# A change to a kernel

A Trainium2 kernel in Tile for eight cores. Each change is traced through the code before it is run; then its result is given, and at the end why.

## The inputs

From the reference program:

~~~python
D_MODEL = 1024
BATCH = 1
SEQ = 1024
DEPTH = 1
GRID_W = 64
CTX_LEN = 256
HEAD_DIM = 64
DIFF_HEADS = 4
DIFF_V_DIM = 2 * HEAD_DIM
GQA_HEADS = 8
GQA_KV_HEADS = 2
MIX_WIDTH = DIFF_HEADS * DIFF_V_DIM + GQA_HEADS * HEAD_DIM
IN_SIZES = (DIFF_HEADS * 2 * HEAD_DIM, DIFF_HEADS * 2 * HEAD_DIM, DIFF_HEADS * DIFF_V_DIM,
            GQA_HEADS * HEAD_DIM, GQA_KV_HEADS * HEAD_DIM, GQA_KV_HEADS * HEAD_DIM)
IN_WIDTH = sum(IN_SIZES)
ROPE_THETA = 10000.0
Q_BLOCK = 128
N_EXPERTS = 64
N_GROUPS = 8
TOPK_GROUPS = 4
TOP_K = 8
EXPERT_DIM = 256
SHARED_DIM = 256
ROUTED_SCALE = 2.5
EXPERT_BLOCK = 256
N_MOD = 6
EPS = 1e-6
kernel_name = "hybrid_diffattn_gqa_moe_dit_block"
_drawn_inputs = setup_float32
def setup_float32(seed: int = 0) -> dict:
    key = jax.random.key(0)
    ks = jax.random.split(key, 32)
    f32 = jnp.float32
    def nrm(k, shape, scale):
        return jax.random.normal(k, shape, f32) * scale
    def gain(k, shape):
        return 1.0 + 0.1 * jax.random.normal(k, shape, f32)
    L, D = DEPTH, D_MODEL
    return {
        "x": nrm(ks[0], (BATCH, SEQ, D), 1.0),
        "c": nrm(ks[1], (BATCH, D), 1.0),
        "ctx": nrm(ks[2], (BATCH, CTX_LEN, D), 1.0),
        "c_ctx": nrm(ks[3], (D,), 1.0),
        "w_mod": nrm(ks[4], (L, D, N_MOD * D), D ** -0.5),
        "b_mod": nrm(ks[5], (L, N_MOD * D), 0.02),
        "g_pre_mix": gain(ks[6], (L, D)),
        "g_post_mix": gain(ks[7], (L, D)),
        "w_in": nrm(ks[8], (L, D, IN_WIDTH), D ** -0.5),
        "q_norm_g": gain(ks[9], (L, HEAD_DIM)),
        "k_norm_g": gain(ks[10], (L, HEAD_DIM)),
        "lambda_q1": nrm(ks[11], (L, HEAD_DIM), 0.1),
        "lambda_k1": nrm(ks[12], (L, HEAD_DIM), 0.1),
        "lambda_q2": nrm(ks[13], (L, HEAD_DIM), 0.1),
        "lambda_k2": nrm(ks[14], (L, HEAD_DIM), 0.1),
        "subln_g": gain(ks[15], (L, DIFF_V_DIM)),
        "w_out": nrm(ks[16], (L, MIX_WIDTH, D), MIX_WIDTH ** -0.5),
        "g_pre_ffn": gain(ks[17], (L, D)),
        "g_post_ffn": gain(ks[18], (L, D)),
        "w_router": nrm(ks[19], (L, D, N_EXPERTS), D ** -0.5),
        "router_bias": nrm(ks[20], (L, N_EXPERTS), 0.01),
        "w_exp_gate": nrm(ks[21], (L, N_EXPERTS, D, EXPERT_DIM), D ** -0.5),
        "w_exp_up": nrm(ks[22], (L, N_EXPERTS, D, EXPERT_DIM), D ** -0.5),
        "w_exp_down": nrm(ks[23], (L, N_EXPERTS, EXPERT_DIM, D), EXPERT_DIM ** -0.5),
        "w_sh_gate": nrm(ks[24], (L, D, SHARED_DIM), D ** -0.5),
        "w_sh_up": nrm(ks[25], (L, D, SHARED_DIM), D ** -0.5),
        "w_sh_down": nrm(ks[26], (L, SHARED_DIM, D), SHARED_DIM ** -0.5),
    }
def setup_float32(seed=0):
    import zlib
    import numpy as np
    out = dict(_drawn_inputs(seed))
    spreads = {}
    factors = {}
    for name, (base, spread) in spreads.items():
        noise = np.random.default_rng([zlib.crc32(name.encode()), seed]).standard_normal(out[name].shape)
        drawn = base * np.exp(spread * noise) if base else spread * noise
        out[name] = __import__('jax').numpy.asarray(drawn.astype(out[name].dtype))
    for name, factor in factors.items():
        out[name] = (out[name] * factor).astype(out[name].dtype)
    return out
def setup_inputs():
    return {k: jnp.asarray(v).astype(jnp.bfloat16) for k, v in setup_float32(0).items()}
~~~

## The kernel

This version passes the check below. Parts that the changes do not touch are left out, as marked.

~~~python
from contextlib import ExitStack
import numpy as np
import concourse.bass as bass
from concourse import mybir
BF = mybir.dt.bfloat16
FH = mybir.dt.float16
F32 = mybir.dt.float32
I32 = mybir.dt.int32
ACT = mybir.ActivationFunctionType
ALU = mybir.AluOpType
AX = mybir.AxisListType
ET = mybir.EngineType
RG = [list(range(8))]
EPS = 1e-6
NXB = 5
NXM = 8
NXW = 3
PADROWS = 128
BOUND = 480.0
NEARLY = 3
NMID = 6
DEPTH = 3
NP = 10
def input_shard_spec():
    return {}
# ... lines 26 to 42 left out
def kernel(tc, ins, outs):
    nc = tc.nc
    out = outs[0]
    es = ExitStack()
    with es:
        _body(tc, nc, ins, out, es)
def _body(tc, nc, ins, out, es):
    PE, DVE, SC, GP, SY = nc.tensor, nc.vector, nc.scalar, nc.gpsimd, nc.sync
# ... lines 51 to 58 left out
    iop_np = np.tile(np.arange(128, dtype=np.float32)[None] + 1, (128, 1))
# ... lines 60 to 64 left out
    c32 = np.concatenate([
        tokid,
        1025.0 + p_,
        np.tile(np.arange(8, dtype=np.float32)[None] * 8, (128, 1)),
# ... lines 69 to 73 left out
    pid_d = nc.inline_tensor(np.tile(np.arange(8, dtype=np.float32)[:, None], (1, 128)), name="pidtab")
    per = es.enter_context(tc.sbuf_pool(name="per", bufs=1))
    es_a = ExitStack()
    atp = es_a.enter_context(tc.sbuf_pool(name="atp", bufs=1))
    pp = es_a.enter_context(tc.sbuf_pool(name="pp", bufs=NP))
    dr = es.enter_context(tc.tile_pool(name="dr", bufs=1, space=bass.MemoryType.DRAM))
# ... lines 80 to 91 left out
    cv = fr.tile([128, 8, 2], BF, name="cv")
    wm1 = fx.tile([128, 8, 256], BF, name="wm1")
    bm1 = fr.tile([128, 2], BF, name="bm1")
    gpre = fr.tile([128, 8], BF, name="gpre")
    c16t = fr.tile([128, 640 + 2048], FH, name="c16t")
    cbft = per.tile([128, 256], BF, name="cbft")
    c32t = per.tile([128, c32.shape[1]], F32, name="c32t")
    qkg = fr.tile([128, 2], BF, name="qkg")
    wraw = fr.tile([128, 8, 448], BF, name="wraw")
    wm2 = fr.tile([128, 8, 512], BF, name="wm2")
    bm2 = fr.tile([128, 512], BF, name="bm2")
    gvec = fr.tile([128, 3, 1024], BF, name="gvec")
    gmx = fr.tile([128, 2, 64], BF, name="gmx")
    xown = atp.tile([128, 1024], BF, name="xown")
    sublc = atp.tile([128, 1], BF, name="sublc")
    rbias = per.tile([128, 64], BF, name="rbias")
    lamv = atp.tile([128, 4, 64], BF, name="lamv")
    wout = atp.tile([128, 8, 1024], BF, name="wout")
    wrt = per.tile([128, 8, 64], BF, name="wrt")
    wshg = per.tile([128, 8, 512], BF, name="wshg")
    wshd = per.tile([128, 2, 1024], BF, name="wshd")
    ident = per.tile([128, 128], FH, name="ident")
    tri = per.tile([128, 128], FH, name="tri")
    ones = per.tile([128, 128], FH, name="ones")
    iop = per.tile([128, 128], FH, name="iop")
    SC.dma_start(out=cv[:, :, 0], in_=ins["c"].rearrange("o (p k) -> p (o k)", p=128))
    xsb = []
    xsrc = [x_t[:, 2 * i:2 * i + 2, :] for i in range(4)] + [ctx_t]
    for i in range(5):
        xsb.append(xst.tile([128, 2, 1024], BF, name="xt"))
    def ldx(i):
        SY.dma_start(out=xsb[i][:], in_=xsrc[i][:, :, :])
# ... lines 124 to 126 left out
    SY.dma_start(out=c32t[:], in_=c32_d[:, :])
    with nc.allow_non_contiguous_dma(reason="small per-partition vectors"):
        SY.dma_start(out=bm1[:], in_=bmod[:, bass.ds(pid * 256, 256)].rearrange("o (g p) -> p (o g)", p=128))
        SY.dma_start(out=gpre[:], in_=ins["g_pre_mix"].rearrange("o (k p) -> p (o k)", p=128))
# ... lines 131 to 144 left out
    hd = dr.tile([1024 + PADROWS, 1024], FH, name="hd")
    acc = dr.tile([1024 + PADROWS, 1024], BF, name="acc")
    zt = atp.tile([128, 1024], BF, name="zt")
    GP.memset(zt[:], 0.0)
    ps_es = ExitStack()
    pmm = ps_es.enter_context(tc.psum_pool(name="pmm", bufs=1))
    ssp = pmm.tile([128, 512], F32, name="m0")
# ... lines 152 to 155 left out
    def bank_of(name):
        return pools[name[0]].tile([128, 512], F32, name=name)
# ... lines 158 to 160 left out
    V = atp.tile([128, 10, 194], FH, name="V")
    GP.memset(V[:, :, 0:1], 1.0)
    GP.memset(V[:, :, 193:194], 1.0)
    sall = fr.tile([128, 5, 4], F32, name="sall")
    DVE.memset(sall[:], 0.0)
    g32 = fr.tile([128, 2], F32, name="g32")
    DVE.memset(g32[0:64, :], 1.0)
    csil = fr.tile([128, 8, 2], FH, name="csil")
    epst = per.tile([128, 4], F32, name="epst")
    DVE.memset(epst[:], EPS)
    mhalf = per.tile([128, 4], F32, name="mhalf")
    GP.memset(mhalf[:], -0.5)
    dum = fr.tile([128, 4], F32, name="dum")
# ... lines 174 to 181 left out
    m1 = fr.tile([128, 2, 2], F32, name="m1")
    m1i = DVE.tensor_tensor(out=m1[:], in0=mp[:, 0:4].rearrange("p (g v) -> p g v", g=2),
                      in1=bm1[:].unsqueeze(2).to_broadcast([128, 2, 2]), op=ALU.add)
    w0 = SY.dma_start(out=xsb[2][:], in_=xsrc[2][:, :, :])
    ldx(3)
# ... lines 187 to 199 left out
    pidf = per.tile([128, 1], F32, name="pidf")
# ... lines 201 to 222 left out
    tc.add_manual_dep(w0.ins, m1i.ins.name, mybir.DependencyInfo(mybir.DependencyClass.Sync, mybir.DependencyReason.DATA),
                      reason="the exchange goes first")
    ev1 = fr.tile([128, 8, 4], F32, name="ev1")
    with tc.collective(replica_groups=RG, shared_outs=[ev1[:]], sems=1) as cc:
        (r,) = cc.sems
        n = cc.remote_dma_broadcast_einops(ev1[:], m1[:].rearrange("p a b -> p (a b)"), remote_sem=r,
                                           repeat="R p f -> S p R f")
        cc.wait_inc(r, n, acquire=[ev1[:]])
    shv = ev1[:, 0:4, :].rearrange("p r (g v) -> p (r g) v", g=2)
    scv = ev1[:, 4:8, :].rearrange("p r (g v) -> p (r g) v", g=2)
    xnT = fr.tile([128, 8, 1280], FH, name="xnT")
    ssx = fr.tile([128, 10], F32, name="ssx")
    rsx = fr.tile([128, 10], F32, name="rsx")
    junk = fx.tile([128, 1024], BF, name="junk")
    junk2 = fx.tile([128, 1024], BF, name="junk2")
    def xsq(i, j, act):
        t = 2 * i + j
        if act:
            SC.activation(junk[:], xsb[i][:, j, :], ACT.Square, accum_out=ssx[:, t:t + 1])
        else:
            DVE.tensor_tensor_reduce(out=junk2[:], in0=xsb[i][:, j, :], in1=xsb[i][:, j, :], op0=ALU.mult, op1=ALU.add,
                                     scale=1.0, scalar=0.0, accum_out=ssx[:, t:t + 1])
    def xr(i):
        sl = slice(2 * i, 2 * i + 2)
        SC.activation(rsx[:, sl], ssx[:, sl], ACT.Sqrt, scale=1.0 / 1024, bias=epst[:, 0:1])
    def xa(i):
        xsq(i, 0, True)
        xsq(i, 1, i == 3)
        xr(i)
    def xb(i):
        xrec(i)
        xt_(xn_(i))
    def xrec(i):
        sl = slice(2 * i, 2 * i + 2)
        DVE.reciprocal(rsx[:, sl], rsx[:, sl])
    def xn_(i):
        r = []
        for j in range(2):
            t = 2 * i + j
            xn = xnp.tile([128, 1024], FH, name="xn")
            DVE.tensor_scalar(xn[:], xsb[i][:, j, :], rsx[:, t:t + 1], None, ALU.mult)
            r.append((t, xn))
        return r
    def xt_(xns):
        for t, xn in xns:
            pt = psf.tile([128, 8, 128], FH, name="pt")
            for k in range(8):
                PE.transpose(pt[:, k, :], xn[:, k * 128:(k + 1) * 128], ident[:])
            pts.append((t, pt))
    pts = []
    def xc():
        while pts:
            xc1(SC.copy if pts[0][0] % 2 else DVE.tensor_copy)
    def xc1(f):
        t, pt = pts.pop(0)
        f(xnT[:, :, t * 128:(t + 1) * 128], pt[:])
    qT = atp.tile([128, 1024], FH, name="qT")
    kT = atp.tile([128, 1280], FH, name="kT")
    Wx = fr.tile([128, 8, 448], FH, name="Wx")
    Wc = fr.tile([128, 8, 320], FH, name="Wc")
    cosg, rotg = [], []
    qkb = fr.tile([128, 4], F32, name="qkb")
    F_ = [None] * 5
    C_ = {}
    def qM(i, bank, halves=(0, 1)):
        (dst, W, c0, bias, tok0, n, which, rope, slot) = CH[i]
        if 0 in halves:
            C_[i] = dict(p=bank_of(bank))
        for h in halves:
            for k in range(4 * h, 4 * h + 4):
                PE.matmul(C_[i]["p"][:, 0:n], lhsT=W[:, k, c0:c0 + 128], rhs=xnT[:, k, tok0:tok0 + n], start=(k == 0), stop=(k == 7))
    def qf(i):
        (dst, W, c0, bias, tok0, n, which, rope, slot) = CH[i]
        f = tmp.tile([128, 512], FH, name="f")
        SC.activation(f[:, 0:n], C_[i]["p"][:, 0:n], ACT.Identity, bias=bias)
        C_[i]["f"] = f
    def sq(i):
        (dst, W, c0, bias, tok0, n, which, rope, slot) = CH[i]
        f = C_[i]["f"]
        C_[i]["sq"] = tmp.tile([128, 512], BF, name="sq")
        DVE.tensor_tensor(out=C_[i]["sq"][:, 0:n], in0=f[:, 0:n], in1=f[:, 0:n], op=ALU.mult)
    def t1(i):
        (dst, W, c0, bias, tok0, n, which, rope, slot) = CH[i]
        C_[i]["t1"] = tmp.tile([128, 512], FH, name="t1")
        GP.tensor_tensor(out=C_[i]["t1"][:, 0:n], in0=C_[i]["f"][:, 0:n], in1=cosg[which][:, tok0:tok0 + n], op=ALU.mult)
    def rp(i, bank=None):
        (dst, W, c0, bias, tok0, n, which, rope, slot) = CH[i]
        if rope:
            C_[i]["rp"] = bank_of(bank)
            PE.matmul(C_[i]["rp"][:, 0:n], lhsT=rotg[which][:], rhs=C_[i]["f"][:, 0:n], start=True, stop=True)
        for t in range(n // 128):
            PE.matmul(ssp[:, 8 * slot + 2 * t:8 * slot + 2 * t + 2], lhsT=C_[i]["sq"][:, t * 128:(t + 1) * 128], rhs=blk2,
                      start=True, stop=True)
    def sv(i):
        nt, slot = CH[i][5] // 128, CH[i][8]
        return nt, slot, ssp[:, 8 * slot:8 * slot + 2 * nt].rearrange("p (t u) -> p t u", u=2)
    def qa(i):
        nt, slot, v = sv(i)
        C_[i]["q4"] = tmp.tile([128, 4], F32, name="q4")
        SC.activation(C_[i]["q4"][:, 0:nt], v[:, :, 1], ACT.Sqrt, scale=1.0 / 64, bias=epst[:, 0:1])
    def rec(i):
        nt, slot, v = sv(i)
        C_[i]["r4"] = tmp.tile([128, 4], FH, name="r4")
        with nc.allow_low_precision("q and k are held in float16"):
            DVE.reciprocal(C_[i]["r4"][:, 0:nt], C_[i]["q4"][:, 0:nt])
        DVE.tensor_copy(sall[:, slot, 0:nt], v[:, :, 0])
    def qp(i):
        nt, slot, v = sv(i)
        q4 = tmp.tile([128, 4], F32, name="q4")
        C_[i]["r4"] = tmp.tile([128, 4], FH, name="r4")
        DVE.tensor_scalar(q4[:, 0:nt], v[:, :, 1], 1.0 / 64, EPS, ALU.mult, ALU.add)
        GP.tensor_tensor(out=C_[i]["r4"][:, 0:nt], in0=q4[:, 0:nt], in1=mhalf[:, 0:nt], op=ALU.pow)
        DVE.tensor_copy(sall[:, slot, 0:nt], v[:, :, 0])
    def t2(i):
        (dst, W, c0, bias, tok0, n, which, rope, slot) = CH[i]
        c = C_[i]
        d = dst[:, tok0:tok0 + n]
        if rope:
            t2 = tmp.tile([128, 512], FH, name="t2")
            DVE.tensor_tensor(out=t2[:, 0:n], in0=c["rp"][:, 0:n], in1=sinT[:, tok0:tok0 + n], op=ALU.mult)
            DVE.tensor_tensor(out=d, in0=c["t1"][:, 0:n], in1=t2[:, 0:n], op=ALU.add)
        else:
            DVE.tensor_scalar(d, c["f"][:, 0:n], g32[:, which:which + 1], None, ALU.mult)
    def qr(i, bank):
        F = bank_of(bank)
        for t in range(CH[i][5] // 128):
            PE.matmul(F[:, t * 128:(t + 1) * 128], lhsT=C_[i]["r4"][:, t:t + 1].to_broadcast([128, 128]), rhs=ident[:],
                      start=True, stop=True)
        C_[i]["F"] = F
    def qz(i):
        (dst, W, c0, bias, tok0, n, which, rope, slot) = CH[i]
        d = dst[:, tok0:tok0 + n]
        DVE.tensor_tensor(out=d[64:128, :], in0=d[64:128, :], in1=C_[i]["F"][64:128, 0:n], op=ALU.mult)
    def v_mm(t):
        W, off, v = (Wx, 256, 0) if t < 8 else (Wc, 128, 1)
        p = C_["v"] = bank_of("m1")
        for u in range(2):
            for k in range(8):
                PE.matmul(p[:, u * 192:(u + 1) * 192], lhsT=xnT[:, k, (t + u) * 128:(t + u + 1) * 128], rhs=W[:, k, off:off + 192],
                          start=(k == 0), stop=(k == 7))
    def v_ev(t):
        DVE.tensor_tensor(out=V[:, t:t + 2, 1:193], in0=C_["v"][:, 0:384].rearrange("p (u c) -> p u c", u=2),
                          in1=vb[:, int(t >= 8), :].unsqueeze(1).to_broadcast([128, 2, 192]), op=ALU.add)
    CH = {
# ... lines 367 to 372 left out
    def warm(n):
        w = bank_of("x0")
        for i in range(n):
            PE.matmul(w[:], lhsT=wm1[:, 0, 0:128], rhs=wm1[:, 0:2, :].rearrange("p k n -> p (k n)"), start=True, stop=True)
# ... lines 377 to 380 left out
    sc1 = fr.tile([128, 8, 2], F32, name="sc1")
    DVE.scalar_tensor_tensor(sc1[:], scv, 1.0, gpre[:].unsqueeze(2).to_broadcast([128, 8, 2]), ALU.add, ALU.mult)
    sh16 = fr.tile([128, 8, 2], FH, name="sh16")
# ... lines 384 to 410 left out
    def scale_W(eng, W, w0, r0, n, v, ks):
        for k in ks:
            if eng is GP:
                GP.tensor_scalar(W[:, k, w0:w0 + n], wraw[:, k, r0:r0 + n], sc1[:, k, v:v + 1], 0.0, ALU.mult, ALU.add)
            else:
                DVE.tensor_scalar(W[:, k, w0:w0 + n], wraw[:, k, r0:r0 + n], sc1[:, k, v:v + 1], None, ALU.mult)
    mix = atp.tile([128, 8, 128], FH, name="mix")
    mixg = atp.tile([128, 8, 64], FH, name="mixg")
    Ps, Os, at_es = {}, {}, ExitStack()
    def S(i):
        qc, kt = divmod(i, 10)
        s = pss.tile([128, 2, 512], F32, name="s")
        for u in range(2):
            PE.matmul(s[:, u, :], lhsT=kT[64 * u:64 * u + 64, kt * 128:(kt + 1) * 128],
                      rhs=qT[64 * u:64 * u + 64, qc * 512:(qc + 1) * 512], start=True, stop=True)
        Ps[i] = pp.tile([128, 2, 512], BF, name="P")
        SC.activation(Ps[i][:], s[:], ACT.Exp, scale=0.125)
    def O(i):
        qc, kt = divmod(i, 10)
        if kt == 0:
            Os[qc] = [bank_of(b)[:].rearrange("p (j c) -> p j c", j=2) for b in (("m0", "m1") if qc else ("o0", "o1"))]
        P = Ps.pop(i)
        for j in range(4):
            o = Os[qc][j // 2][:, j % 2, :]
            PE.matmul(o[:, 0:129], lhsT=P[:, 0, j * 128:(j + 1) * 128], rhs=V[:, kt, 0:129],
                      start=(kt == 0 and j % 2 == 0), stop=(kt == 9), skip_group_check=True)
            PE.matmul(o[:, 129:194], lhsT=P[:, 1, j * 128:(j + 1) * 128], rhs=V[:, kt, 129:194],
                      start=False, stop=(kt == 9), skip_group_check=True)
    def norm(qc):
        for h in range(2):
            o = Os[qc][h]
            rc = atp.tile([128, 2, 2], F32, name=f"rc{qc}{h}")
            sl = slice(4 * qc + 2 * h, 4 * qc + 2 * h + 2)
            DVE.reciprocal(rc[:, :, 0:1], o[:, :, 0:1])
            DVE.reciprocal(rc[:, :, 1:2], o[:, :, 193:194])
            DVE.tensor_tensor(out=mix[:, sl, :], in0=o[:, :, 1:129], in1=rc[:, :, 0:1].to_broadcast([128, 2, 128]), op=ALU.mult)
            DVE.tensor_tensor(out=mixg[:, sl, :], in0=o[:, :, 129:193], in1=rc[:, :, 1:2].to_broadcast([128, 2, 64]), op=ALU.mult)
# ... lines 448 to 452 left out
    for i in (1, 0):
        cg = fr.tile([128, 1024], FH, name=f"cosg{i}")
        rg = fr.tile([128, 128], FH, name=f"rotg{i}")
# ... lines 456 to 478 left out
    bvs = fr.tile([128, 4], FH, name="bvs")
# ... lines 480 to 498 left out
    vb = fr.tile([128, 2, 192], F32, name="vb")
# ... lines 500 to 516 left out
    def add_slots(pool, slots):
        for e in reversed(slots):
            wgu[e] = pool.tile([128, 8, 512], BF, name=f"wgu{e}")
            wd[e] = pool.tile([128, 2, 1024], BF, name=f"wd{e}")
    def load_expert(slot, ex):
        return [
            SY.dma_start(out=wgu[slot][:, :, 0:256], in_=weg[:, bass.ds(ex, 1)].rearrange("p e k n -> p (e k) n")),
            SY.dma_start(out=wgu[slot][:, :, 256:512], in_=weu[:, bass.ds(ex, 1)].rearrange("p e k n -> p (e k) n")),
            SY.dma_start(out=wd[slot][:], in_=wed[:, bass.ds(ex, 1)].rearrange("p e k n -> p (e k) n")),
        ]
    def after(later, earlier):
        tc.add_manual_dep(later.ins, earlier.ins.name,
                          mybir.DependencyInfo(mybir.DependencyClass.Sync, mybir.DependencyReason.DATA), reason="queue order")
    add_slots(es_l.enter_context(tc.sbuf_pool(name="late1", bufs=1, reuse_waits="tile", side="right")), range(NEARLY))
    load_expert(0, pid * 8)
    marks = per.tile([128, 4], F32, name="marks")
    def mark(c):
        return GP.memset(marks[:, c:c + 1], 0.0)
    def zero_acc(qs, first=None):
        for q in qs:
            d = SY.dma_start(out=accv[:, q, :], in_=zt[:])
            if first is not None:
                after(d, first)
# ... lines 540 to 583 left out
    m2c = fr.tile([128, 4], FH, name="m2c")
# ... lines 585 to 587 left out
    for g in range(4):
        PE.matmul(mp2[:, g * 128:(g + 1) * 128], lhsT=m2c[:, g:g + 1].to_broadcast([128, 128]), rhs=ident[:], start=True, stop=True)
    m2 = fr.tile([128, 512], FH, name="m2")
    m2i = DVE.tensor_tensor(out=m2[:], in0=mp2[:], in1=bm2[:], op=ALU.add)
    ev2 = atp.tile([128, 8, 512], FH, name="ev2")
    with tc.collective(replica_groups=RG, shared_outs=[ev2[:]], sems=1) as cc:
        (r,) = cc.sems
        n = cc.remote_dma_broadcast_einops(ev2[:], m2[:], remote_sem=r, repeat="R p f -> S p R f")
        cc.wait_inc(r, n, acquire=[ev2[:]])
    ev2v = ev2[:].rearrange("p (a b) f -> p a (b f)", a=4)
    G1 = atp.tile([128, 1024], FH, name="G1")
    S2 = atp.tile([128, 1024], FH, name="S2")
    G2 = per.tile([128, 1024], FH, name="G2")
    SH2 = ev2v[:, 1, :]
    for e in range(1, NEARLY):
        for d in load_expert(e, pid * 8 + e):
            after(d, m2i)
    SY.dma_start(out=hd[1024:, :], in_=zt[:].bitcast(FH))
    zero_acc(range(2))
    v_mm(6)
# ... lines 608 to 624 left out
    lm = atp.tile([128, 8], F32, name="lm")
    lj = atp.tile([128, 64], F32, name="lj")
    for i in range(2):
        DVE.tensor_tensor_reduce(out=lj[:], in0=lamv[:, 2 * i, :], in1=lamv[:, 2 * i + 1, :], op0=ALU.mult,
                                 op1=ALU.add, scale=1.0, scalar=0.0, accum_out=lm[:, i:i + 1])
    SC.activation(lm[:, 2:4], lm[:, 0:2], ACT.Exp)
    DVE.tensor_tensor(out=lm[:, 4:5], in0=lm[:, 2:3], in1=lm[:, 3:4], op=ALU.subtract)
    lam_init = 0.8 - 0.6
    DVE.tensor_scalar(lm[:, 5:6], lm[:, 4:5], lam_init, -1.0, ALU.add, ALU.mult)
    sub8 = atp.tile([128, 1], F32, name="sub8")
# ... lines 635 to 656 left out
    nq = fr.tile([128, 24], F32, name="nq")
    DVE.tensor_scalar(nq[:, 0:20], sall[:].rearrange("p a b -> p (a b)"), BOUND, None, ALU.is_ge)
    gm2 = fr.tile([128, 2], F32, name="gm2")
    DVE.tensor_reduce(out=gm2[:], in_=gmx[:], axis=AX.X, op=ALU.max, apply_absolute_value=True)
    DVE.tensor_tensor(out=gm2[:, 0:1], in0=gm2[:, 0:1], in1=gm2[:, 1:2], op=ALU.mult)
    DVE.tensor_scalar(nq[:, 20:21], gm2[:, 0:1], BOUND / 64.0, None, ALU.is_ge)
    bad16 = fr.tile([128, 1], FH, name="bad16")
    DVE.tensor_reduce(out=bad16[:], in_=nq[:, 0:21], axis=AX.X, op=ALU.max)
    bps = bank_of("o0")
    PE.matmul(bps[:, 0:1], lhsT=ones[:], rhs=bad16[:], start=True, stop=True)
    badi = per.tile([128, 1], I32, name="badi")
# ... lines 668 to 678 left out
    with tc.If(badv > 0):
        with ExitStack() as ea:
            pw = ea.enter_context(tc.sbuf_pool(name="slow", bufs=2, reuse_waits="tile"))
            ps1 = ea.enter_context(tc.psum_pool(name="sps", bufs=1))
            with tc.For_i(0, 8, 1) as qt:
                qs_ = pw.tile([128, 128], FH, name="qs")
                DVE.tensor_copy(qs_[:], qT[:, bass.ds(qt * 128, 128)])
                for u in range(2):
                    s = ps1.tile([128, 1280], F32, name="s")
# ... lines 688 to 690 left out
                    m = pw.tile([128, 2], F32, name="m")
                    DVE.reduce_max(m[:, 0:1], s[:], axis=AX.X)
                    DVE.tensor_scalar(m[:, 1:2], m[:, 0:1], -0.125, None, ALU.mult)
                    P = pw.tile([128, 1280], FH, name="P")
                    SC.activation(P[:], s[:], ACT.Exp, scale=0.125, bias=m[:, 1:2])
                    PT = pw.tile([128, 10, 128], FH, name="PT")
                    for h in range(2):
                        pt = ps1.tile([128, 5, 128], FH, name="pt")
# ... lines 699 to 702 left out
                    o = ps1.tile([128, 256], F32, name="o")
                    c0, w, sc, vc = (0, 128, 0, 1) if u == 0 else (129, 64, 64, 0)
                    for kt in range(10):
                        PE.matmul(o[:, 0:w + 1], lhsT=PT[:, kt, :], rhs=V[:, kt, c0:c0 + w + 1], start=(kt == 0), stop=(kt == 9))
                    DVE.reciprocal(m[:, 0:1], o[:, sc:sc + 1])
                    DVE.tensor_scalar((mixg if u else mix)[:, bass.ds(qt, 1), :].rearrange("p o f -> p (o f)"), o[:, vc:vc + w], m[:, 0:1], None, ALU.mult)
    es_mm = ExitStack()
    es_mm.enter_context(tc.manual_schedule(engines={ET.PE, ET.DVE, ET.Activation, ET.Pool, ET.SP}))
    pe_es = ExitStack()
    wk = pe_es.enter_context(tc.sbuf_pool(name="wk", bufs=1, reuse_waits="tile"))
    pb_es = ExitStack()
    psb = pb_es.enter_context(tc.psum_pool(name="psb", bufs=1))
    psa_es = ExitStack()
    ps = psa_es.enter_context(tc.psum_pool(name="ps2", bufs=1))
    st = per.tile([128, 24], F32, name="st")
    bank = psb.tile([128, 512], F32, name="tabbank")
    def warm(n):
        for _ in range(n):
            PE.matmul(bank[:], lhsT=identb, rhs=wshg[:, 0, :], start=True, stop=True)
    warm(1)
    SC.activation(st[:, 20:21], bank[:, 0:1], ACT.Sqrt, scale=0.0, bias=epst[:, 0:1])
    bank = psb.tile([128, 512], F32, name="tabbank")
    warm(5)
    mixall = atp.tile([128, 8, 128], FH, name="mixall")
    mixgall = atp.tile([128, 8, 64], FH, name="mixgall")
    with tc.collective(replica_groups=RG, shared_outs=[mixall[:], mixgall[:]], sems=1) as cc:
        (r,) = cc.sems
        n = cc.remote_dma_broadcast_einops(mixall[:], mix[:], remote_sem=r, rearrange="R p S f -> S p R f")
        n += cc.remote_dma_broadcast_einops(mixgall[:], mixg[:], remote_sem=r, rearrange="R p S f -> S p R f")
        mixed_out = mark(0)
        cc.wait_inc(r, n, acquire=[mixall[:], mixgall[:]])
    mv = mixall[:].rearrange("p (h u) f -> p h u f", u=2)
    pt = ps.tile([128, 8, 128], FH, name="ptm")
    mixT = wk.tile([128, 8, 128], FH, name="mixT")
    for k in range(4, 8):
        PE.transpose(pt[:, k, :], mixgall[:, 2 * k - 8:2 * k - 6, :].rearrange("p a b -> p (a b)"), ident[:])
    dd = wk.tile([128, 4, 128], F32, name="dd")
    for h in (0, 2):
        ddi = DVE.scalar_tensor_tensor(dd[:, h:h + 2, :], mv[:, h:h + 2, 1, :], lm[:, 5:6], mv[:, h:h + 2, 0, :], ALU.mult, ALU.add)
    queue = []
    for e in range(NEARLY, NMID):
        for d in load_expert(e, pid * 8 + e):
            after(d, mixed_out)
    sqj = wk.tile([128, 512], BF, name="sqj")
    for h in range(2):
        SC.activation(sqj[:, 0:128], dd[:, h, :], ACT.Square, accum_out=st[:, h:h + 1])
        DVE.tensor_tensor_reduce(out=sqj[:, 128:256], in0=dd[:, 2 + h, :], in1=dd[:, 2 + h, :], op0=ALU.mult, op1=ALU.add,
                                 scale=1.0, scalar=0.0, accum_out=st[:, 2 + h:3 + h])
    SC.activation(st[:, 4:8], st[:, 0:4], ACT.Sqrt, scale=1.0 / 128, bias=epst[:, 0:1])
    SC.copy(mixT[:, 4:8, :], pt[:, 4:8, :])
    DVE.reciprocal(st[:, 4:8], st[:, 4:8])
    hf = [slice(0, 512), slice(512, 1024)]
    ao = [ps.tile([128, 512], F32, name=f"ao{h}") for h in range(2)]
    warm(4)
    mixed = wk.tile([128, 4, 128], FH, name="mixed")
    ptd = ps.tile([128, 4, 128], FH, name="ptn")
    for h in range(2):
        for k in range(4, 8):
            PE.matmul(ao[h][:], lhsT=mixT[:, k, :], rhs=wout[:, k, hf[h]], start=(k == 4), stop=False)
        if h == 0:
            for g in range(4):
                DVE.tensor_scalar(mixed[:, g, :], dd[:, g, :], st[:, 4 + g:5 + g], None, ALU.mult)
                PE.transpose(ptd[:, g, :], mixed[:, g, :], ident[:])
            DVE.tensor_copy(mixT[:, 0:4, :], ptd[:])
    aG = wk.tile([128, 1024], F32, name="aG")
    x1 = per.tile([128, 1024], F32, name="x1")
    x1S = aG
    h2 = wk.tile([128, 1024], FH, name="h2")
    for h in range(2):
        for k in range(4):
            PE.matmul(ao[h][:], lhsT=mixT[:, k, :], rhs=woutd[:, k, hf[h]], start=False, stop=(k == 3))
        SC.activation(sqj[:], ao[h][:], ACT.Square, accum_out=st[:, 8 + h:9 + h])
        DVE.tensor_tensor(out=aG[:, hf[h]], in0=ao[h][:], in1=G1[:, hf[h]], op=ALU.mult)
    def rstd(c):
        DVE.tensor_tensor(out=st[:, c:c + 1], in0=st[:, c:c + 1], in1=st[:, c + 1:c + 2], op=ALU.add)
        SC.activation(st[:, c + 1:c + 2], st[:, c:c + 1], ACT.Sqrt, scale=1.0 / 1024, bias=epst[:, 0:1])
        DVE.reciprocal(st[:, c + 2:c + 3], st[:, c + 1:c + 2])
        return st[:, c + 2:c + 3]
    r1 = rstd(8)
    warm(20)
    for h in range(2):
        DVE.scalar_tensor_tensor(x1[:, hf[h]], aG[:, hf[h]], r1, xown[:, hf[h]], ALU.mult, ALU.add)
        SC.activation(sqj[:], x1[:, hf[h]], ACT.Square, accum_out=st[:, 11 + h:12 + h])
    DVE.tensor_tensor(out=x1S[:, hf[0]], in0=x1[:, hf[0]], in1=S2[:, hf[0]], op=ALU.mult)
    DVE.tensor_tensor(out=st[:, 11:12], in0=st[:, 11:12], in1=st[:, 12:13], op=ALU.add)
    SC.activation(st[:, 12:13], st[:, 11:12], ACT.Sqrt, scale=1.0 / 1024, bias=epst[:, 0:1])
    SC.activation(st[:, 21:22], epst[:, 0:1], ACT.Sigmoid)
    DVE.tensor_tensor(out=x1S[:, hf[1]], in0=x1[:, hf[1]], in1=S2[:, hf[1]], op=ALU.mult)
    r2 = st[:, 13:14]
    DVE.reciprocal(r2, st[:, 12:13])
    h2T = mixT
    pt2 = [ps.tile([128, 4, 128], FH, name=n) for n in ("ptm", "ptn")]
    for h in range(2):
        DVE.scalar_tensor_tensor(h2[:, hf[h]], x1S[:, hf[h]], r2, SH2[:, hf[h]], ALU.mult, ALU.add)
        for k in range(4):
            PE.transpose(pt2[h][:, k, :], h2[:, (4 * h + k) * 128:(4 * h + k + 1) * 128], ident[:])
    with tc.collective(replica_groups=RG, shared_outs=[hd[0:1024, :]], sems=1) as cc:
        (r,) = cc.sems
        n = cc.remote_dma_broadcast_einops(hd[0:1024, :], h2[:], remote_sem=r, repeat="R p f -> S (R p) f")
        zero_acc(range(2, 4), mark(1))
        cc.wait_inc(r, n, acquire=[hd[0:1024, :]])
    for h in range(2):
        (DVE.tensor_copy if h else SC.copy)(h2T[:, 4 * h:4 * h + 4, :], pt2[h][:])
    lg = ps.tile([128, 512], F32, name="lg")
    for k in range(8):
        PE.matmul(lg[:, 0:64], lhsT=h2T[:, k, :], rhs=wrt[:, k, :], start=(k == 0), stop=(k == 7))
    sg = wk.tile([128, 64], F32, name="sg")
    SC.activation(sg[:], lg[:, 0:64], ACT.Sigmoid)
    ss = wk.tile([128, 64], F32, name="ss")
    DVE.tensor_tensor(out=ss[:], in0=sg[:], in1=rbias[:], op=ALU.add)
    g8 = wk.tile([128, 8, 8], F32, name="g8")
    for g in range(8):
        DVE.max(g8[:, g, :], ss[:, 8 * g:8 * g + 8])
    gs = wk.tile([128, 8], F32, name="gs")
    DVE.tensor_tensor(out=gs[:], in0=g8[:, :, 0], in1=g8[:, :, 1], op=ALU.add)
    gsort = wk.tile([128, 8], F32, name="gsort")
    DVE.max(gsort[:], gs[:])
    gm = wk.tile([128, 8], F32, name="gm")
    DVE.tensor_scalar(gm[:], gs[:], gsort[:, 3:4], -1e30, ALU.is_lt, ALU.mult)
    msk = wk.tile([128, 8, 8], F32, name="msk")
    DVE.tensor_tensor(out=msk[:], in0=ss[:].rearrange("p (g e) -> p g e", g=8),
                      in1=gm[:].unsqueeze(2).to_broadcast([128, 8, 8]), op=ALU.add)
    t8 = wk.tile([128, 8], F32, name="t8")
    DVE.max(t8[:], msk[:].rearrange("p g e -> p (g e)"))
    wsel = wk.tile([128, 64], F32, name="wsel")
    DVE.scalar_tensor_tensor(wsel[:], msk[:].rearrange("p g e -> p (g e)"), t8[:, 7:8], sg[:], ALU.is_ge, ALU.mult,
                             accum_out=st[:, 14:15])
    DVE.reciprocal(st[:, 15:16], st[:, 14:15])
    wS = wk.tile([128, 64], FH, name="wS")
    DVE.tensor_scalar(wS[:], wsel[:], st[:, 15:16], 2.5, ALU.mult, ALU.mult)
    wall = per.tile([128, 8, 64], FH, name="wall")
    with tc.collective(replica_groups=RG, shared_outs=[wall[:]], sems=1) as cc:
        (r,) = cc.sems
        n = cc.remote_dma_broadcast_einops(wall[:], wS[:], remote_sem=r, repeat="R p f -> S p R f")
        routed_out = mark(2)
        zero_acc(range(4, 9), routed_out)
        cc.wait_inc(r, n, acquire=[wall[:]])
    sgu = ps.tile([128, 512], F32, name="lg")
    for k in range(8):
        PE.matmul(sgu[:], lhsT=h2T[:, k, :], rhs=wshg[:, k, :], start=(k == 0), stop=(k == 7))
    ssil = wk.tile([128, 256], F32, name="ssil")
    SC.activation(ssil[:], sgu[:, 0:256], ACT.Silu)
    sact = wk.tile([128, 256], BF, name="sact")
    DVE.tensor_tensor(out=sact[:], in0=sgu[:, 256:512], in1=ssil[:], op=ALU.mult)
    pa = ps.tile([128, 2, 128], BF, name="pa")
    for k in range(2):
        PE.transpose(pa[:, k, :], sact[:, k * 128:(k + 1) * 128], identb)
    sactT = per.tile([128, 2, 128], BF, name="sactT")
# ... lines 851 to 858 left out
    xw = mo_es.enter_context(tc.sbuf_pool(name="xw", bufs=1, reuse_waits="tile"))
    mo = mo_es.enter_context(tc.sbuf_pool(name="mo", bufs=3, reuse_waits="tile"))
    wgu += [xw.tile([128, 8, 512], BF, name=f"wgux{e}") for e in range(NXW)]
    wd += [xw.tile([128, 2, 1024], BF, name=f"wdx{e}") for e in range(NXW)]
    pm_es = ExitStack()
    pm = pm_es.enter_context(tc.psum_pool(name="pm", bufs=2))
    py = pm_es.enter_context(tc.psum_pool(name="py", bufs=2))
    NB = 8 + NXM
    pj = pm_es.enter_context(tc.psum_pool(name="pj", bufs=1))
    jkm = pj.tile([128, 512], F32, name="jkm")
    bank = psb.tile([128, 512], F32, name="tabbank")
    cpl, tbs = bank[:, 0:64], bank[:, 128:128 + 2 * NB]
    cnt = py.tile([128, 512], F32, name="y")[:, 0:64]
    tw = tabp.tile([128, 8, NB, 2], FH, name="tw")
    GP.tensor_copy(tw[:, :, :, 0], tokid_t.unsqueeze(2).to_broadcast([128, 8, NB]))
    gnum = tabp.tile([128, 8], F32, name="gnum")
    GP.tensor_scalar(gnum[:], g8_t, pidf[:], 0.0, ALU.add, ALU.add)
    ML = tabp.tile([128, 8, 8], FH, name="ML")
    wloc = wall[:, :, bass.ds(pid * 8, 8)]
    DVE.tensor_scalar(ML[:], wloc, 0.0, None, ALU.is_gt)
    ML2 = ML[:].rearrange("p j e -> p (j e)")
    MA = tabp.tile([128, 512], FH, name="MA")
    DVE.tensor_scalar(MA[:], wall[:].rearrange("p j e -> p (j e)"), 0.0, None, ALU.is_gt)
    PE.matmul(cpl, lhsT=tri[:], rhs=ML2, start=True, stop=False, skip_group_check=True)
    for d in range(1, 8):
        PE.matmul(cpl[:, 8 * d:64], lhsT=ones[:], rhs=ML2[:, 0:64 - 8 * d], start=False, stop=(d == 7), skip_group_check=True)
    for j in range(8):
        PE.matmul(cnt, lhsT=ones[:], rhs=MA[:, 64 * j:64 * j + 64], start=(j == 0), stop=(j == 7), skip_group_check=True)
    lo1 = tabp.tile([128, 8, NB], F32, name="lo1")
    DVE.scalar_tensor_tensor(lo1[:, :, 0:8], cpl.rearrange("p (j e) -> p j e", j=8), 1.0, ML[:], ALU.add, ALU.mult)
    DVE.tensor_copy(tw[:, :, 0:8, 1], wloc)
    idx = per.tile([128, NB], I32, name="idx")
    wts = per.tile([128, NB], F32, name="wts")
    tf = tabp.tile([128, NB], F32, name="tf")
    oph = {}
    def onehot(b):
        oph[b] = ohp.tile([128, 8, 128], FH, name="oph")
        DVE.tensor_tensor(out=oph[b][:], in0=iop[:].unsqueeze(1).to_broadcast([128, 8, 128]),
                          in1=lo1[:, :, b:b + 1].to_broadcast([128, 8, 128]), op=ALU.is_equal)
    def table(b):
        for j in range(8):
            PE.matmul(tbs[:, 2 * b:2 * b + 2], lhsT=oph[b][:, j, :], rhs=tw[:, j, b, :], start=(j == 0), stop=(j == 7),
                      skip_group_check=True)
    def finish(b):
        DVE.tensor_scalar(tf[:, b:b + 1], tbs[:, 2 * b:2 * b + 1], 0.0, padrow_t, ALU.is_equal, ALU.mult)
        DVE.scalar_tensor_tensor(idx[:, b:b + 1], tf[:, b:b + 1], -1.0, tbs[:, 2 * b:2 * b + 1], ALU.add, ALU.add)
        return DVE.tensor_copy(wts[:, b:b + 1], tbs[:, 2 * b + 1:2 * b + 2])
    hgs, hgT, aTs, gus = {}, {}, {}, {}
    def gather(b):
        hgs[b] = mo.tile([128, 1024], FH, name="hg")
        GP.indirect_dma_start(out=hgs[b][:], out_offset=None, in_=hd[:],
                              in_offset=bass.IndirectOffsetOnAxis(ap=idx[:, b:b + 1], axis=0))
    def sT(b):
        tp = pm.tile([128, 8, 128], FH, name="tp")
        for k in range(8):
            PE.transpose(tp[:, k, :], hgs[b][:, k * 128:(k + 1) * 128], ident[:])
        hgT[b] = mo.tile([128, 8, 128], FH, name="hgT")
        DVE.tensor_copy(hgT[b][:], tp[:])
    def sU(b, ws):
        gu = pm.tile([128, 4, 128], F32, name="gu")
        for c in range(4):
            for k in range(8):
                PE.matmul(gu[:, c, :], lhsT=wgu[ws][:, k, c * 128:(c + 1) * 128], rhs=hgT[b][:, k, :], start=(k == 0), stop=(k == 7),
                          skip_group_check=True)
        sl = mo.tile([128, 2, 128], F32, name="sl")
        SC.activation(sl[:], gu[:, 0:2, :], ACT.Silu)
        gus[b] = gu, sl
    def sM(b):
        gu, sl = gus.pop(b)
        aTs[b] = mo.tile([128, 2, 128], BF, name="aT")
        DVE.tensor_tensor(out=aTs[b][:], in0=gu[:, 2:4, :], in1=sl[:], op=ALU.mult)
    def sY(b, ws, both=False):
        ys = mo.tile([128, 1024], BF, name="ys")
        y = [py.tile([128, 512], F32, name="y") for _ in range(2)]
# ... lines 933 to 942 left out
    def slot(b):
        return b if b < 8 + NXW else b - 8 - NXW
    xs = tabp.tile([128, 6, 64], F32, name="xs")
    nbi = tabp.tile([128, 64], I32, name="nbi")
    xv = tabp.tile([128, 4, NXM], F32, name="xv")
    gidi = tabp.tile([128, NXM], I32, name="gidi")
    ovi = tabp.tile([128, 1], I32, name="ovi")
    def ranges():
        DVE.tensor_scalar(nbi[:], cnt, 127.0, None, ALU.add)
        DVE.tensor_scalar(nbi[:], nbi[:], 7, None, ALU.logical_shift_right)
        DVE.tensor_scalar(xs[:, 0, :], nbi[:], -1.0, 0.0, ALU.add, ALU.max)
        DVE.tensor_tensor_scan(xs[:, 1, :], one_t, xs[:, 0, :], 0.0, ALU.mult, ALU.add)
    def numbers(m0, n):
        m = slice(m0, m0 + n)
        DVE.tensor_tensor(out=le[:, 0:n, :], in0=xs[:, 1:2, :].to_broadcast([128, n, 64]),
                          in1=gnum[:, m].unsqueeze(2).to_broadcast([128, n, 64]), op=ALU.is_le)
        DVE.tensor_reduce(out=xv[:, 0, m], in_=le[:, 0:n, :], axis=AX.X, op=ALU.add)
        DVE.tensor_scalar(gidi[:, m], xv[:, 0, m], 63.0, None, ALU.min)
    def levels(m0, n):
        m = slice(m0, m0 + n)
        DVE.tensor_tensor(out=le[:, 0:n, :], in0=le[:, 0:n, :], in1=xs[:, 0:1, :].to_broadcast([128, n, 64]), op=ALU.mult)
        DVE.tensor_reduce(out=xv[:, 1, m], in_=le[:, 0:n, :], axis=AX.X, op=ALU.add)
        DVE.scalar_tensor_tensor(xv[:, 2, m], gnum[:, m], 1.0, xv[:, 1, m], ALU.add, ALU.subtract)
        DVE.tensor_scalar(xv[:, 3, m], xv[:, 0, m], 63.5, 1000.0, ALU.is_ge, ALU.mult)
        DVE.tensor_tensor(out=xv[:, 2, m], in0=xv[:, 2, m], in1=xv[:, 3, m], op=ALU.add)
        DVE.tensor_scalar(xv[:, 2, m], xv[:, 2, m], 128.0, None, ALU.mult)
    R1 = tabp.tile([128, 512], F32, name="R1")
    R1v = R1[:].rearrange("p (j e) -> p j e", j=8)
    le = tabp.tile([128, NXM, 64], F32, name="le")
    why = "the value is a clamped expert number"
    def expert_registers(m0, n):
        return nc.values_load_multi_w_load_instructions(gidi[0:1, m0:m0 + n], engines=(ET.SP, ET.Pool), min_val=0, max_val=63,
                                                        skip_runtime_bounds_check_because=why)[1]
    def columns(m, g):
        GP.tensor_scalar(lo1[:, :, 8 + m], R1v[:, :, bass.ds(g, 1)].rearrange("p j o -> p (j o)"), xv[:, 2, m:m + 1], 0.0,
                         ALU.subtract, ALU.add)
        GP.tensor_copy(tw[:, :, 8 + m, 1], wall[:, :, bass.ds(g, 1)].rearrange("p j o -> p (j o)"))
    def warmy(n):
        for _ in range(n):
            PE.matmul(jkm[:], lhsT=tri[:], rhs=MA[:], start=True, stop=True)
    def load_pieces(w, e):
        for c in range(2):
            for k in range(2):
                src = (weg, weu)[c][:, e, 4 * k:4 * k + 4].rearrange("p e k n -> p (e k) n")
                queue.append(SY.dma_start(out=wgu[w][:, 4 * k:4 * k + 4, 256 * c:256 * c + 256], in_=src))
        for k in range(2):
            queue.append(SY.dma_start(out=wd[w][:, k:k + 1, :], in_=wed[:, e, k:k + 1].rearrange("p e k n -> p (e k) n")))
        for i in range(len(queue) - 6, len(queue)):
            after(queue[i], queue[i - DEPTH])
    def load_extra(m):
        load_pieces(slot(8 + m), bass.ds(gids[m], 1))
    NBS = 8 + NXB
    onehot(0)
    table(0)
    cpa = py.tile([128, 512], F32, name="y")
    PE.matmul(cpa[:], lhsT=tri[:], rhs=MA[:], start=True, stop=False, skip_group_check=True)
    for d in range(1, 8):
        PE.matmul(cpa[:, 64 * d:512], lhsT=ones[:], rhs=MA[:, 0:512 - 64 * d], start=False, stop=(d == 7), skip_group_check=True)
    finish(0)
    gather(0)
    onehot(1)
    table(1)
    ranges()
    fin1 = finish(1)
    gather(1)
    queue += [routed_out] * DEPTH
# ... lines 1009 to 1018 left out
    for b in range(NBS):
        sU(b, slot(b))
        if b == 0:
            table(2)
            finish(2)
            gather(2)
        elif b + 3 < NBS:
# ... lines 1026 to 1032 left out
        if b + 3 < NBS:
            finish(b + 3)
            gather(b + 3)
        if 0 <= b - 3 < NXB:
# ... lines 1037 to 1047 left out
        if b == 6:
            DVE.tensor_scalar(ovi[:], xs[:, 1, 63:64], 8.0 * NXB + 0.5, None, ALU.is_ge)
        if b == 9:
            ovv = nc.values_load(ovi[0:1, 0:1], min_val=0, max_val=1, skip_runtime_bounds_check_because="a comparison gives 0 or 1")
# ... lines 1052 to 1076 left out
    hf = [slice(0, 512), slice(512, 1024)]
    ya = [fin.tile([128, 8, 512], BF, name=f"ya{h}") for h in range(2)]
    yo = [pf.tile([128, 512], F32, name=f"yo{h}") for h in range(2)]
    jk = pf.tile([128, 512], F32, name="jk")
    with tc.collective(replica_groups=RG, shared_outs=[ya[0][:], ya[1][:]], sems=2) as cc:
# ... lines 1082 to 1087 left out
        for i in range(36):
            PE.matmul(jk[:], lhsT=identb, rhs=wshd[:, 0, 0:512], start=True, stop=True)
            if i == 0:
                SC.activation(st[:, 20:21], jk[:, 0:1], ACT.Sqrt, scale=0.0, bias=epst[:, 0:1])
                jk = pf.tile([128, 512], F32, name="jk2")
        for h in range(2):
            cc.wait_inc(cc.sems[h], n, acquire=[ya[h][:]])
    sqf = fin.tile([128, 512], BF, name="sqf")
    ot = fin.tile([128, 1024], F32, name="ot")
    ob = fin.tile([128, 1024], BF, name="obf")
    oall = fin.tile([128, 8, 1024], BF, name="oall")
# ... lines 1099 to 1102 left out
        DVE.tensor_tensor(out=ot[:, hf[h]], in0=yo[h][:], in1=G2[:, hf[h]], op=ALU.mult)
    DVE.tensor_tensor(out=st[:, 16:17], in0=st[:, 16:17], in1=st[:, 17:18], op=ALU.add)
# ... lines 1105 to 1109 left out
    with tc.collective(replica_groups=RG, shared_outs=[oall[:]], sems=2) as cc:
        for h in range(2):
            n = cc.remote_dma_broadcast_einops(oall[:, :, hf[h]], ob[:, hf[h]], remote_sem=cc.sems[h], repeat="R p f -> S p R f")
        for h in range(2):
            cc.wait_inc(cc.sems[h], n, acquire=[oall[:, :, hf[h]]])
    for h in range(2):
        (SY if h else SC).dma_start(out=ov[:, :, hf[h]], in_=oall[:, :, hf[h]])
~~~

## The check

Each version is built for the chip and then run in the instruction-level simulator with its race detector on. The run must end, and the outputs must be finite and agree with the reference within bounds. A version can fail by a data race, a semaphore race, a deadlock, NaN or inf, wrong values, a read of memory that it has not written, or a refusal by the build. The simulator fills memory that was never written with NaN and refuses most reads of bytes that still belong to an earlier tile. Tile gives a tile its slot at its first write; tiles of one tag take their slots in the order in which the code first writes them, while other ready work may be reordered; a deadlock over slots is found when the kernel is built.

## Change 1, to the kernel above

~~~diff
--- before.py
+++ after.py
@@ -593,6 +593,7 @@
     with tc.collective(replica_groups=RG, shared_outs=[ev2[:]], sems=1) as cc:
         (r,) = cc.sems
         n = cc.remote_dma_broadcast_einops(ev2[:], m2[:], remote_sem=r, repeat="R p f -> S p R f")
+        mod_out = mark(3)
         cc.wait_inc(r, n, acquire=[ev2[:]])
     ev2v = ev2[:].rearrange("p (a b) f -> p a (b f)", a=4)
     G1 = atp.tile([128, 1024], FH, name="G1")
@@ -601,9 +602,8 @@
     SH2 = ev2v[:, 1, :]
     for e in range(1, NEARLY):
         for d in load_expert(e, pid * 8 + e):
-            after(d, m2i)
+            after(d, mod_out)
     SY.dma_start(out=hd[1024:, :], in_=zt[:].bitcast(FH))
-    zero_acc(range(2))
     v_mm(6)
     S(8)
     v_ev(6)
@@ -743,6 +743,7 @@
     for e in range(NEARLY, NMID):
         for d in load_expert(e, pid * 8 + e):
             after(d, mixed_out)
+    zero_acc(range(3), mixed_out)
     sqj = wk.tile([128, 512], BF, name="sqj")
     for h in range(2):
         SC.activation(sqj[:, 0:128], dd[:, h, :], ACT.Square, accum_out=st[:, h:h + 1])
@@ -796,47 +797,45 @@
         DVE.scalar_tensor_tensor(h2[:, hf[h]], x1S[:, hf[h]], r2, SH2[:, hf[h]], ALU.mult, ALU.add)
         for k in range(4):
             PE.transpose(pt2[h][:, k, :], h2[:, (4 * h + k) * 128:(4 * h + k + 1) * 128], ident[:])
-    with tc.collective(replica_groups=RG, shared_outs=[hd[0:1024, :]], sems=1) as cc:
-        (r,) = cc.sems
-        n = cc.remote_dma_broadcast_einops(hd[0:1024, :], h2[:], remote_sem=r, repeat="R p f -> S (R p) f")
-        zero_acc(range(2, 4), mark(1))
-        cc.wait_inc(r, n, acquire=[hd[0:1024, :]])
-    for h in range(2):
-        (DVE.tensor_copy if h else SC.copy)(h2T[:, 4 * h:4 * h + 4, :], pt2[h][:])
-    lg = ps.tile([128, 512], F32, name="lg")
-    for k in range(8):
-        PE.matmul(lg[:, 0:64], lhsT=h2T[:, k, :], rhs=wrt[:, k, :], start=(k == 0), stop=(k == 7))
-    sg = wk.tile([128, 64], F32, name="sg")
-    SC.activation(sg[:], lg[:, 0:64], ACT.Sigmoid)
-    ss = wk.tile([128, 64], F32, name="ss")
-    DVE.tensor_tensor(out=ss[:], in0=sg[:], in1=rbias[:], op=ALU.add)
-    g8 = wk.tile([128, 8, 8], F32, name="g8")
-    for g in range(8):
-        DVE.max(g8[:, g, :], ss[:, 8 * g:8 * g + 8])
-    gs = wk.tile([128, 8], F32, name="gs")
-    DVE.tensor_tensor(out=gs[:], in0=g8[:, :, 0], in1=g8[:, :, 1], op=ALU.add)
-    gsort = wk.tile([128, 8], F32, name="gsort")
-    DVE.max(gsort[:], gs[:])
-    gm = wk.tile([128, 8], F32, name="gm")
-    DVE.tensor_scalar(gm[:], gs[:], gsort[:, 3:4], -1e30, ALU.is_lt, ALU.mult)
-    msk = wk.tile([128, 8, 8], F32, name="msk")
-    DVE.tensor_tensor(out=msk[:], in0=ss[:].rearrange("p (g e) -> p g e", g=8),
-                      in1=gm[:].unsqueeze(2).to_broadcast([128, 8, 8]), op=ALU.add)
-    t8 = wk.tile([128, 8], F32, name="t8")
-    DVE.max(t8[:], msk[:].rearrange("p g e -> p (g e)"))
-    wsel = wk.tile([128, 64], F32, name="wsel")
-    DVE.scalar_tensor_tensor(wsel[:], msk[:].rearrange("p g e -> p (g e)"), t8[:, 7:8], sg[:], ALU.is_ge, ALU.mult,
-                             accum_out=st[:, 14:15])
-    DVE.reciprocal(st[:, 15:16], st[:, 14:15])
-    wS = wk.tile([128, 64], FH, name="wS")
-    DVE.tensor_scalar(wS[:], wsel[:], st[:, 15:16], 2.5, ALU.mult, ALU.mult)
+    def send_h2(cc, h):
+        return cc.remote_dma_broadcast_einops(hd[0:1024, hf[h]], h2[:, hf[h]], remote_sem=cc.sems[h], repeat="R p f -> S (R p) f")
     wall = per.tile([128, 8, 64], FH, name="wall")
-    with tc.collective(replica_groups=RG, shared_outs=[wall[:]], sems=1) as cc:
-        (r,) = cc.sems
-        n = cc.remote_dma_broadcast_einops(wall[:], wS[:], remote_sem=r, repeat="R p f -> S p R f")
-        routed_out = mark(2)
-        zero_acc(range(4, 9), routed_out)
-        cc.wait_inc(r, n, acquire=[wall[:]])
+    with tc.collective(replica_groups=RG, shared_outs=[hd[0:1024, hf[0]], hd[0:1024, hf[1]], wall[:]], sems=3) as cc:
+        n = send_h2(cc, 0)
+        for h in range(2):
+            (DVE.tensor_copy if h else SC.copy)(h2T[:, 4 * h:4 * h + 4, :], pt2[h][:])
+        lg = ps.tile([128, 512], F32, name="lg")
+        for k in range(8):
+            PE.matmul(lg[:, 0:64], lhsT=h2T[:, k, :], rhs=wrt[:, k, :], start=(k == 0), stop=(k == 7))
+        sg = wk.tile([128, 64], F32, name="sg")
+        SC.activation(sg[:], lg[:, 0:64], ACT.Sigmoid)
+        ss = wk.tile([128, 64], F32, name="ss")
+        DVE.tensor_tensor(out=ss[:], in0=sg[:], in1=rbias[:], op=ALU.add)
+        g8 = wk.tile([128, 8, 8], F32, name="g8")
+        for g in range(8):
+            DVE.max(g8[:, g, :], ss[:, 8 * g:8 * g + 8])
+        gs = wk.tile([128, 8], F32, name="gs")
+        DVE.tensor_tensor(out=gs[:], in0=g8[:, :, 0], in1=g8[:, :, 1], op=ALU.add)
+        gsort = wk.tile([128, 8], F32, name="gsort")
+        DVE.max(gsort[:], gs[:])
+        gm = wk.tile([128, 8], F32, name="gm")
+        DVE.tensor_scalar(gm[:], gs[:], gsort[:, 3:4], -1e30, ALU.is_lt, ALU.mult)
+        msk = wk.tile([128, 8, 8], F32, name="msk")
+        DVE.tensor_tensor(out=msk[:], in0=ss[:].rearrange("p (g e) -> p g e", g=8),
+                          in1=gm[:].unsqueeze(2).to_broadcast([128, 8, 8]), op=ALU.add)
+        t8 = wk.tile([128, 8], F32, name="t8")
+        DVE.max(t8[:], msk[:].rearrange("p g e -> p (g e)"))
+        wsel = wk.tile([128, 64], F32, name="wsel")
+        DVE.scalar_tensor_tensor(wsel[:], msk[:].rearrange("p g e -> p (g e)"), t8[:, 7:8], sg[:], ALU.is_ge, ALU.mult,
+                                 accum_out=st[:, 14:15])
+        DVE.reciprocal(st[:, 15:16], st[:, 14:15])
+        wS = wk.tile([128, 64], FH, name="wS")
+        DVE.tensor_scalar(wS[:], wsel[:], st[:, 15:16], 2.5, ALU.mult, ALU.mult)
+        nw = cc.remote_dma_broadcast_einops(wall[:], wS[:], remote_sem=cc.sems[2], repeat="R p f -> S p R f")
+        send_h2(cc, 1)
+        cc.wait_inc(cc.sems[2], nw, acquire=[wall[:]])
+        for h in range(2):
+            cc.wait_inc(cc.sems[h], n, acquire=[hd[0:1024, hf[h]]])
     sgu = ps.tile([128, 512], F32, name="lg")
     for k in range(8):
         PE.matmul(sgu[:], lhsT=h2T[:, k, :], rhs=wshg[:, k, :], start=(k == 0), stop=(k == 7))
@@ -1003,9 +1002,11 @@
     onehot(1)
     table(1)
     ranges()
-    fin1 = finish(1)
+    finish(1)
     gather(1)
-    queue += [routed_out] * DEPTH
+    gathered = mark(2)
+    zero_acc(range(3, 9), gathered)
+    queue += [gathered] * DEPTH
     for e in range(NMID, 8):
         load_pieces(e, bass.ds(pid * 8 + e, 1))
     numbers(0, NXB)
~~~

### Trace

1. The diff, in order.
 - `mod_out = mark(3)`: a Pool memset of `marks[:, 3:4]` inside the `ev2` collective.
 - Experts 1 and 2 load after `mod_out` instead of `m2i`; `zero_acc(range(2))` goes.
 - `zero_acc(range(3), mixed_out)` comes after the loads of experts 3 to 5. It reads `zt` and writes `accv[:, 0..2]`.
 - The `hd` and `wall` collectives merge into one with `sems=3`. `hd` goes in column halves, the router code moves inside, and `mark(1)`, `routed_out` and two `zero_acc` calls go.
 - `fin1` is dropped, `gathered = mark(2)` follows `gather(1)`, `zero_acc(range(3, 9), gathered)` follows it, and `queue` is seeded with `gathered`.

2. `marks` columns. `marks` is `[128, 4]`, and the marks used are now 3, 0 and 2. Column 3 is in bounds, and no column is written twice in the printed lines. `mark` returns the instruction of `GP.memset`, and `after` uses `.ins` of it, as it does for `mixed_out`. The operand is SBUF, which Pool may write.

3. Could the wait on `mod_out` close a cycle? Experts 1 and 2 are loaded by SP after a Pool memset. That memset depends on nothing that those loads produce, and its dependency is of class Sync. `wgu[1]`, `wgu[2]` and their `wd` come from `late1`, opened earlier by `add_slots(..., range(NEARLY))`. Nothing in the `ev2` exchange reads them. No cycle appears.

4. Coverage of `acc`. It has 1024 + 128 rows, which is nine blocks of 128.
 - Before: 0-1, 2-3, 4-8.
 - After: `range(3)` gives 0, 1, 2 and `range(3, 9)` gives 3 to 8.
 Each block is zeroed once, so the count agrees.

5. Semaphores of the merged collective. `sems[0]` receives the first half of `hd`, `sems[1]` the second, and `sems[2]` receives `wall`. `n` is taken from half 0 and reused for half 1. Both sends have source `[128, 512]` and the same pattern, so the counts are equal. Each wait has its own semaphore. No two streams share one, which is the hazard the Trainium skill describes for DMAs in flight on a single semaphore.

6. Does a core wait inside the collective before it sends? The code sends half 0, computes the router, sends `wall`, sends half 1, and only then runs the three `wait_inc` lines. The router reads `h2T`, `wrt` and `rbias`, all local. No `wait_inc` precedes a send in this block, so the cores cannot block each other here through these three counts.

7. Data in that block. `h2T` is `mixT`, filled from `pt2` by the two copies before the logits matmul. Both halves of `h2` are written before either send. `lg`, `sg` and `wS` are written before they are read, as before. `hd[1024:, :]` is still filled from `zt` in the earlier place. The columns `hf[0]` and `hf[1]` together make the 1024 columns that the gather reads, and each half is acquired.

8. Removed names. `routed_out` had two printed uses, both replaced. `fin1` has no printed use. Lines 1009 to 1018 are left out, so nothing is claimed about them.

9. The first moved `zero_acc`. `range(3)` runs after `mixed_out`, just after `mixall` is received. `zt = atp.tile([128, 1024], BF, name="zt")` was zeroed by Pool near the start. `atp` still serves there: `xown`, `G1` and `S2` of the same pool are read later, in `aG`, `x1` and `x1S`. That read is good.

10. The second moved `zero_acc`. Each of its six DMAs is `SY.dma_start(out=accv[:, q, :], in_=zt[:])`. It now stands after `gather(1)`, so after `xw`, `mo`, `pm` and `py` were opened. Does `zt` still own its bytes there? `atp` and `pp` were both entered in `es_a`, a stack separate from `es`. The close of `es_a` is not printed, so the space has to decide.

11. Bytes per partition if `es_a` were still open at that point.
 - One expert: `wgu` 8·512·2 = 8192 and `wd` 2·1024·2 = 4096, so 12288. Eight take 98304.
 - `xw`: 3 · 12288 = 36864.
 - `mo`: `hg` 2048, `hgT` 2048, `sl` 1024, `aT` 512, `ys` 2048 = 7680, times 3 = 23040.
 - `pp`: `P` 2·512·2 = 2048, times 10 = 20480.
 - `atp`, printed tiles: `zt` 2048, `xown` 2048, `wout` 16384, `V` 3880, `qT` 2048, `kT` 2560, `mix` 2048, `mixg` 1024, `mixall` 2048, `mixgall` 1024, `ev2` 8192, `G1` 2048, `S2` 2048, `lamv` 512 = 47912.
 The sum is 226600, without `per`, whose `wshg`, `wshd` and `x1` alone add 16384: 242984. The Trainium skill's SBUF page gives about 208 KiB usable on trn2, or 212992. The passing kernel holds all the experts, `xw` and `mo` together, so `es_a` cannot still be open there. It was closed no later than the opening of these pools.

12. What does this mean for `zt`? In the old code the last `zero_acc`, over blocks 4 to 8, stood inside the `wall` collective, ahead of the left-out lines 851 to 858 and of the new pools. Now six reads of `zt[:]` come after its pool was given back. The diff neither moves `zt` to `per` nor writes a new zero tile. The region left by `es_a` is needed by the late pools.

13. Trip by trip: q = 3 is the first bad source, q = 5 a middle one, q = 8 the last, the pad rows. Each waits on `gathered`, so comes after the issue of `gather(0)` and `gather(1)`, which write `hg` in `mo`. If an overlapping tile waited for the last reader of `zt`, that reader would wait on `gathered`, which would close a cycle. If it did not wait, the bytes would belong to the new tile and the read would be unordered with its writes. Exactly which late tile covers `zt` is not printed.

14. Forecast. The merged collective, the marks and the zero-block coverage hold. The fault is `zero_acc(range(3, 9), gathered)`, which uses `zt` as a source after `es_a` must have been released. It is met on every schedule. The most direct form is a read of bytes no longer owned by `zt`; a build refusal, a slot deadlock or a race report are other faces of the same lifetime fault.

Verdict before the run: it reads memory that it has not written, or goes out of bounds (chance of passing: 6 in 100).

### Result

The version deadlocked.

~~~text
concourse.bass_interp.DeadlockException: Deadlock detected!
Core 0, ins I-1535, BassTilePoolBoundary (release boundary of pool atp) from kernel.py::854 deadlocked waiting for instruction I-1653, InstDMACopy from kernel.py::537 to complete in instruction I-1535
Core 0, ins I-1535, BassTilePoolBoundary (release boundary of pool atp) from kernel.py::854 deadlocked waiting for instruction I-1654, InstDMACopy from kernel.py::537 to complete in instruction I-1535
Core 0, ins I-1535, BassTilePoolBoundary (release boundary of pool atp) from kernel.py::854 deadlocked waiting for instruction I-3124, BassTileRelease from test.py::544 to start in instruction I-1535
Core 0, ins I-1542, BassTilePoolBoundary (alloc boundary of pool xw) from kernel.py::858 deadlocked waiting for instruction I-1535, BassTilePoolBoundary (release boundary of pool atp) from kernel.py::854 to start in instruction I-1542
Core 0, ins I-1545, BassTilePoolBoundary (alloc boun
~~~

## Trying a fix

Steps 12 and 13 found it. Boundary I-1535 (854) releases `atp` but waits for `zero_acc`'s DMAs I-1653 and I-1654 (537), behind `gathered`; `xw`'s boundary I-1542 (858) waits for I-1535. The message is cut. `zt` needs a pool that outlives them: `per`.

~~~diff
--- before.py
+++ after.py
@@ -145,5 +145,5 @@
     hd = dr.tile([1024 + PADROWS, 1024], FH, name="hd")
     acc = dr.tile([1024 + PADROWS, 1024], BF, name="acc")
-    zt = atp.tile([128, 1024], BF, name="zt")
+    zt = per.tile([128, 1024], BF, name="zt")
     GP.memset(zt[:], 0.0)
     ps_es = ExitStack()
~~~

`per` is entered in `es`, so its zeros outlive the six DMAs and the release of `atp` no longer waits for them. While both pools are open the total stays equal. Afterwards `per` holds 2048 bytes more: eleven expert slots take 135168, `mo` 23040, and the printed `per` and table tiles roughly 35000, under about 208 KiB. Left-out tiles could upset that sum, and the deadlock may have hidden a race in the merged collective, but both look unlikely. Chance of passing: 86 in 100.

The patched version passed the check.

The run confirms that moving `zt` to `per` lets the version pass, with room for 2048 more bytes per partition; the patched version was not run on a chip. For the check it cures the fault and keeps the whole change. It gives up those bytes until `_body` ends; no other printed place needs mending. "Steps 12 and 13 found it" is too strong: step 12 took `atp` as released, and step 13 left the cycle undecided.

## Why change 1 failed

The deciding rule, which the message shows at work, is that a pool's release boundary waits for every reader of its tiles, those written later in the code included. The DMAs wait for `gathered`, a memset that shares no data with the gathers; it stands behind `gather(0)` and `gather(1)` only because `tc.manual_schedule` keeps Pool in the order of the code. The gathers write `hg` tiles in `mo`, which closes the cycle if the allocation of `mo` waits for the release of `atp`. The message shows that wait for `xw` and is cut before it names `mo`, so this link is inferred; the patch, which only moves `zt` out of `atp`, bears it out. In the passing kernel the last reads were tied to `routed_out`, marked in the `wall` collective before `xw` and `mo` were opened.

On a chip. The build stops while the instructions are being ordered, so no program exists and nothing reaches a chip.

The trace in hindsight. Step 14 chose wrongly: "The most direct form is a read of bytes no longer owned by `zt`". Step 12 had already assumed that the six reads come after "its pool was given back", as though the release could pass them. Step 13 wrote nearly the right alternative, that a wait for the last reader of `zt` "would close a cycle", but put the wait on an overlapping tile and left it undecided because that tile is not printed. The tile is not needed: the boundary belongs to the whole pool.

Two reasons elsewhere are false, without effect on the result. Step 6 treats `wait_inc` as a wait that runs; here it executes nothing and holds later accesses to the acquired buffers. Step 9 places `zero_acc(range(3), mixed_out)` "just after `mixall` is received", but `mixed_out` is marked before that `wait_inc`, so the zeroing needs no receipt. The byte sums in step 11 recount correctly; its list of the printed `atp` tiles omits a few small ones (`sublc`, `lm`, `lj`, `sub8` and the `rc` tiles), which would only raise the total. Its finding that `es_a` is closed by then agrees with the message.

To carry over. When a change moves a tile's reads past the closing of its pool, or makes them wait on a later instruction, follow that instruction's dependencies: if it needs a pool whose allocation waits for the release, the release waits for the reads and the reads for the release.
